# A change to a kernel

A Trainium2 kernel in Tile for eight cores. Each change is traced through the code before it is run; then its result is given, and at the end why.

## The inputs

From the reference program:

~~~python
D_MODEL = 2048
BATCH = 1
SEQ = 256
DEPTH = 2
MIX_WIDTH = D_MODEL
DN_HEADS = 8
DN_HEAD_DIM = 128
DN_WIDTH = DN_HEADS * DN_HEAD_DIM
DN_CHUNK = 64
SHORT_CONV = 4
POOL_WINDOWS = (2, 4, 8, 16)
POOL_GROUPS = len(POOL_WINDOWS)
POOL_WIDTH = MIX_WIDTH - DN_WIDTH
POOL_GROUP_DIM = POOL_WIDTH // POOL_GROUPS
EVEN_IN = 4 * DN_WIDTH + 2 * DN_HEADS + POOL_WIDTH
CONF_WIDTH = D_MODEL
CONF_WIN = 31
D_FF = 4 * D_MODEL
N_EVEN = (DEPTH + 1) // 2
N_ODD = DEPTH // 2
EPS = 1e-6
kernel_name = 'hybrid_deltanet_pool_conformer_trunk'
_drawn_inputs = setup_float32
def setup_float32(seed: int = 0) -> dict:
    key = jax.random.key(0)
    ks = jax.random.split(key, 24)
    f32 = jnp.float32
    def nrm(k, shape, fan_in):
        return jax.random.normal(k, shape, f32) * fan_in ** -0.5
    def gain(k, shape):
        return 1.0 + 0.05 * jax.random.normal(k, shape, f32)
    dt = jnp.exp(jax.random.uniform(ks[9], (N_EVEN, DN_HEADS), f32, math.log(1e-3), math.log(1e-1)))
    return {
        'x': jax.random.normal(ks[0], (BATCH, SEQ, D_MODEL), f32),
        'norm_mix_pre': gain(ks[1], (DEPTH, D_MODEL)),
        'norm_mix_post': gain(ks[2], (DEPTH, D_MODEL)),
        'norm_mlp_pre': gain(ks[3], (DEPTH, D_MODEL)),
        'norm_mlp_post': gain(ks[4], (DEPTH, D_MODEL)),
        'even_w_in': nrm(ks[5], (N_EVEN, D_MODEL, EVEN_IN), D_MODEL),
        'even_conv': nrm(ks[6], (N_EVEN, SHORT_CONV, 3 * DN_WIDTH), SHORT_CONV),
        'even_a_log': jnp.log(jax.random.uniform(ks[8], (N_EVEN, DN_HEADS), f32, 1.0, 16.0)),
        'even_dt_bias': dt + jnp.log(-jnp.expm1(-dt)),
        'even_dn_norm': gain(ks[10], (N_EVEN, DN_HEAD_DIM)),
        'even_pool_w': nrm(ks[11], (N_EVEN, POOL_GROUPS, POOL_GROUP_DIM, POOL_GROUP_DIM), POOL_GROUP_DIM),
        'even_pool_scale': gain(ks[12], (N_EVEN, POOL_WIDTH)),
        'even_w_out': nrm(ks[13], (N_EVEN, MIX_WIDTH, D_MODEL), MIX_WIDTH),
        'odd_w_in': nrm(ks[14], (N_ODD, D_MODEL, 2 * CONF_WIDTH), D_MODEL),
        'odd_dw': nrm(ks[15], (N_ODD, CONF_WIN, CONF_WIDTH), CONF_WIN),
        'odd_dw_b': 0.02 * jax.random.normal(ks[16], (N_ODD, CONF_WIDTH), f32),
        'odd_ln_g': gain(ks[17], (N_ODD, CONF_WIDTH)),
        'odd_ln_b': 0.02 * jax.random.normal(ks[18], (N_ODD, CONF_WIDTH), f32),
        'odd_w_out': nrm(ks[19], (N_ODD, CONF_WIDTH, D_MODEL), CONF_WIDTH),
        'mlp_w_up': nrm(ks[20], (DEPTH, D_MODEL, D_FF), D_MODEL),
        'mlp_w_down': nrm(ks[21], (DEPTH, D_FF, D_MODEL), D_FF),
    }
def setup_float32(seed=0):
    import zlib
    import numpy as np
    out = dict(_drawn_inputs(seed))
    spreads = {}
    factors = {'odd_dw_b': 2.668, 'odd_ln_b': 5.446}
    for name, (base, spread) in spreads.items():
        noise = np.random.default_rng([zlib.crc32(name.encode()), seed]).standard_normal(out[name].shape)
        drawn = base * np.exp(spread * noise) if base else spread * noise
        out[name] = __import__('jax').numpy.asarray(drawn.astype(out[name].dtype))
    for name, factor in factors.items():
        out[name] = (out[name] * factor).astype(out[name].dtype)
    return out
def setup_inputs():
    return {k: jnp.asarray(v).astype(jnp.bfloat16) for k, v in setup_float32(0).items()}
~~~

## The kernel

This version passes the check below. Parts that the changes do not touch are left out, as marked.

~~~python
import numpy as np
import ml_dtypes
from concourse import mybir, bass
A = mybir.ActivationFunctionType
O = mybir.AluOpType
BF = mybir.dt.bfloat16
F32 = mybir.dt.float32
AX = mybir.AxisListType
G8 = [list(range(8))]
ALL = ("core_a", "core_b", "hbm")
PAIR = ("core_a", "core_b")
EPS = 1e-6
D = 2048
def input_shard_spec():
    return {
        "even_pool_w": (None, PAIR, "hbm", None),
        "even_pool_scale": (None, PAIR),
        "odd_dw": (None, None, ALL),
        "odd_dw_b": (None, ALL),
        "odd_ln_g": (None, ALL),
        "odd_ln_b": (None, ALL),
        "odd_w_out": (None, ALL, None),
        "mlp_w_up": (None, None, ALL),
        "mlp_w_down": (None, ALL, None),
    }
def _bf(a):
    return np.ascontiguousarray(a.astype(ml_dtypes.bfloat16))
# ... lines 28 to 54 left out
def kernel(tc, ins, outs):
# ... lines 56 to 62 left out
    V, S, P, T = nc.vector, nc.scalar, nc.gpsimd, nc.tensor
    x, out = ins["x"][0], outs[0][0]
    E = mybir.EngineType
# ... lines 66 to 68 left out
    def wload(dst, src):
        d = nc.sync.dma_start(out=dst, in_=src)
        if len(wdma) >= pace[0]:
            tc.add_manual_dep(d.ins, wdma[-pace[0]].ins.name, mybir.DependencyInfo(mybir.DependencyClass.Sync, mybir.DependencyReason.DATA), reason="pace")
        for g_ in gates:
            tc.add_manual_dep(d.ins, g_.ins.name, mybir.DependencyInfo(mybir.DependencyClass.Sync, mybir.DependencyReason.DATA), reason="pace")
        gates.clear()
        wdma.append(d)
        return d
    from contextlib import ExitStack
    with ExitStack() as es:
# ... lines 80 to 84 left out
        def bank(dt=F32, n=512, tag="mm", bufs=None):
            if tag != "mm":
                bufs = 1
            return pp.tile([128, n], dt, name="ps_" + tag, tag=tag, bufs=bufs) if bufs else pp.tile([128, n], dt, name="ps_" + tag, tag=tag)
        def small(name, n=1, dt=F32):
            return ap.tile([128, n], dt, name=name, tag="sm%d" % n, bufs=12)
        half = cp.tile([128, 8], F32, name="half")
        V.memset(half[:], -0.5)
        epsc = cp.tile([128, 4], F32, name="epsc")
# ... lines 94 to 96 left out
        def powm(dst, src, n=1):
            P.tensor_tensor(out=dst, in0=src, in1=half[:, 0:n], op=O.pow)
        l0 = ExitStack()
        wa = l0.enter_context(tc.sbuf_pool(name="wa", bufs=1))
        ca = cp.tile([128, 256], BF, name="ca")
        nc.sync.dma_start(out=ca[:], in_=ca_d[:, :])
        grow = wa.tile([16, 128], BF, name="grow")
        nc.scalar.dma_start(out=grow[:], in_=ins["norm_mix_pre"][0].rearrange("(k p) -> k p", p=128))
        xh = [ap.tile([128, D], BF, name="xh", tag="send") for _ in range(2)]
# ... lines 106 to 110 left out
        gpre = cp.tile([128, 3, 256], BF, name="gpre")
        gpost = cp.tile([128, 4, 256], BF, name="gpost")
        def gain(eng, dst, k, l):
            eng.dma_start(out=dst, in_=ins[k][l].rearrange("(b c) -> b c", b=8).partition_broadcast(16))
        w_in = ins["even_w_in"][0].rearrange("(k p) f -> p k f", p=128)
        wab = wa.tile([128, 16, 16], BF, name="wab")
        nc.sync.dma_start(out=wab[:], in_=w_in[:, :, 4096:4112])
        wq = [wp.tile([128, 8, 512], BF, name="wq%d" % i, tag="w") for i in range(2)]
        wxo = wp.tile([128, 2, 2048], BF, name="wxo", tag="w")
        wx = wxo[:, 1, :].rearrange("p (k c) -> p k c", k=16)
        def load_q(k0, m):
            wload(wq[k0 // 8][:, :, m * 128:(m + 1) * 128], w_in[:, k0:k0 + 8, bass.ds(pid * 128 + m * 1024, 128)])
        oh = cp.tile([128, 16], F32, name="oh")
# ... lines 124 to 128 left out
        xr = [cp.tile([128, 256], F32, name="xr%d" % h) for h in range(2)]
        xrb = [wa.tile([128, 256], BF, name="xrb%d" % h) for h in range(2)]
        cb = cp.tile([128, cb_np.shape[1]], BF, name="cb")
        wload(cb[:], cb_d[:, :])
        zsel = cb[:, 0:135]
        upper = cb[:, 135:263]
        lev = cb[:, 263:1031].rearrange("p (a s c) -> p a s c", a=2, s=3)
        for h in range(2):
            nc.sync.dma_start(out=xrb[h][:], in_=x[bass.ds(pid * 16 + h * 128, 16), :].rearrange("t (b c) -> (t b) c", b=8))
        for k0 in (0, 8):
            wload(wx[:, k0:k0 + 8, :], w_in[:, k0:k0 + 8, bass.ds(pid * 128 + 4112, 128)])
        for k0 in (0, 8):
            load_q(k0, 2)
        for k0 in (0, 8):
            load_q(k0, 3)
        rows = wa.tile([16, 128], BF, name="rows")
        sel = cp.tile([16, 2], F32, name="sel")
        P.dma_start(out=sel[:], in_=sel_d[bass.ds(pidg, 1), :, :].rearrange("a f c -> f (a c)"))
        for q in (1, 0, 2):
            P.dma_start(out=rows[4 * q:4 * q + 4, :], in_=ins["even_conv"][0][:, bass.ds(pidg * 128 + q * 1024, 128)])
        adt = cp.tile([128, 2, 8], BF, name="adt")
        P.dma_start(out=adt[:, 0, :], in_=ins["even_a_log"][0].partition_broadcast(128))
        P.dma_start(out=adt[:, 1, :], in_=ins["even_dt_bias"][0].partition_broadcast(128))
        ident = ca[:, 0:128]
        ones = cp.tile([128, 128], F32, name="ones")
        V.memset(ones[:], 1.0)
        pq = wa.tile([128, 3, 260], BF, name="pq")
        V.memset(pq[:, :, 0:3], 0.0)
        blk = cp.tile([128, 128], F32, name="blk")
        def exchange(dst, src, pat, kind, stream):
            with tc.collective(replica_groups=G8, shared_outs=[dst], sems=1, stream=stream) as cc:
                inc = cc.remote_dma_broadcast_einops(dst, src, remote_sem=cc.sems[0], **{kind: pat})
                cc.wait_inc(cc.sems[0], inc, acquire=[dst])
        stb = pp.tile([128, 512], F32, name="stb", tag="st", bufs=1)
        def stat(n=1):
            return bank(tag="y")[:, 0:n]
        def warm(us):
            while us > 0:
                T.matmul(stb[:, 0:256], ident, ca[:], start=True, stop=True)
                us -= 0.131
        via = {}
        def gather(h, hb, us=0, after=None):
            fill(us)
            ptr = bank(BF, 1024, "tr")
            for c in range(2):
                T.transpose(ptr[:, c * 128:(c + 1) * 128], hb[:, c * 128:(c + 1) * 128], ident)
            hsn = ap.tile([128, 2, 8, 16], BF, name="hsn", tag="hsn")
            hsns[h] = V.tensor_copy(hsn[:], ptr[:, 0:256].rearrange("p (c t b) -> p c b t", c=2, b=8))
            src = hsn[:].rearrange("p c b t -> p (c b t)")
            if h in via:
                m_, hall, close = via.pop(h)
                m_.send(hall[:], src, "R p f -> S p R f", "repeat")
                if close:
                    m_.close()
            else:
                hall = ap.tile([128, 8, 256], BF, name="hall", tag="hall", bufs=3)
                exchange(hall[:], src, "R p f -> S p R f", "repeat", "h%d" % h)
            if after is not None:
                after()
            hv = hall[:].rearrange("p r (c b t) -> p c b r t", c=2, b=8)
            return lambda k: hv[:, k % 2, k // 2]
        gT = cp.tile([128, 16], F32, name="gT")
        ptr = bank(BF, 1024, "tr")
        T.transpose(ptr[:, 0:16], grow[:], ident[0:16, 0:16])
        V.tensor_scalar(gT[:], ptr[:, 0:16], D ** 0.5, None, O.mult)
        hT = wa.tile([128, 16, 256], BF, name="hT")
        sq4 = small("sq4", 4)
        pts = [None] * 4
        def sq_part(h, c):
            src = xh[h][:, c * 1024:(c + 1) * 1024]
            jx = ap.tile([128, D], BF, name="jx", tag="recv")
            acc = sq4[:, 2 * c + h:2 * c + h + 1]
            if h == 0:
                S.activation(jx[:, 0:1024], src, A.Square, accum_out=acc)
            else:
                V.scalar_tensor_tensor(jx[:, 0:1024], src, 1.0, src, O.mult, O.mult, accum_out=acc)
        sq_part(0, 0)
        for c in range(2):
            for i in (2 * c, 2 * c + 1):
                pts[i] = bank(BF, 1024)
            for h in range(2):
                for k in range(8 * c, 8 * c + 8):
                    T.transpose(pts[k // 4][:, (k % 4) * 256 + h * 128:(k % 4) * 256 + h * 128 + 128], xh[h][:, k * 128:(k + 1) * 128], ident)
            sq_part(1, c)
            for k in range(8 * c, 8 * c + 8):
                src = pts[k // 4][:, (k % 4) * 256:(k % 4) * 256 + 256]
                if k // 4 % 2 == 0:
                    S.activation(hT[:, k, :], src, A.Copy, scale=gT[:, k:k + 1])
                else:
                    V.tensor_scalar(hT[:, k, :], src, gT[:, k:k + 1], None, O.mult)
        identf = cp.tile([128, 128], F32, name="identf")
        sq_part(0, 1)
        rr = small("rr", 2)
        V.scalar_tensor_tensor(rr[:], sq4[:, 0:2], EPS * D, sq4[:, 2:4], O.add, O.add)
        powm(rr[:], rr[:], 2)
        V.tensor_copy(identf[:], ident)
        def hk0(k):
            return hT[:, k, :]
        rowsb = wa.tile([16, 128], BF, name="rowsb")
        nc.scalar.dma_start(out=rowsb[0:1, :], in_=ins["even_dn_norm"][:, :])
# ... lines 229 to 231 left out
        mw = wa.tile([128, 2, 256], BF, name="mw")
        P.dma_start(out=mw[:], in_=mw_d[bass.ds(pidg, 1), :, :].rearrange("a (h p) f -> p (a h) f", p=128))
        pw = wa.tile([128, 256], BF, name="pw")
        P.dma_start(out=pw[:], in_=ins["even_pool_w"][0, 0])
        rows2 = wa.tile([64, 128], BF, name="rows2")
# ... lines 237 to 244 left out
        wo = wp.tile([128, 2, D], BF, name="wo", tag="w")
# ... lines 246 to 249 left out
        def load_mlp(l):
            wu = ins["mlp_w_up"][l].rearrange("(k p) f -> p k f", p=128)
            wd = ins["mlp_w_down"][l].rearrange("(k p) f -> p k f", p=128)
            up = [wp.tile([128, 4, 1024], BF, name="wup", tag="w") for _ in range(4)]
            dn = [wp.tile([128, 2, D], BF, name="wdn", tag="w") for _ in range(4)]
            todo = [(up[k // 4][:, k % 4, :], wu[:, k, :]) for k in range(16)]
            for c in (slice(0, 1024), slice(1024, 2048)):
                todo += [(dn[k // 2][:, k % 2, c], wd[:, k, c]) for k in range(8)]
            def load(n, *after):
                gates.extend(after)
                for _ in range(min(n, len(todo))):
                    wload(*todo.pop(0))
            return up, dn, load
        F, Q, recvs, hsns = [], [], {}, {}
        def fill(us):
            while us > 0 and F:
                try:
                    us -= next(F[0])
                except StopIteration:
                    F.pop(0)
        def drain():
            fill(1e9)
        def run(g):
            for _ in g:
                pass
        def side(n):
            for _ in range(min(n, len(Q))):
                Q.pop(0)()
        vt = cp.tile([128, 24], F32, name="vt")
# ... lines 279 to 281 left out
        dconv = wa.tile([128, 12, 128], BF, name="dconv")
        def mkconv(m, act=False):
            for n in range(4 * m, 4 * m + 4):
                if act:
                    S.activation(dconv[:, n, :], ident, A.Copy, scale=vt[:, n:n + 1])
                    continue
                V.tensor_scalar(dconv[:, n, :], ident, vt[:, n:n + 1], None, O.mult)
        dr = wa.tile([128, 2, 128], F32, name="dr", tag="gb")
# ... lines 290 to 292 left out
        prm = wa.tile([128, 2, 8], F32, name="prm")
# ... lines 294 to 299 left out
        abs_ = wa.tile([16, 256], F32, name="abs_")
        pm = {}
        def proj(m, k):
            if m not in pm:
                pm[m] = bank()
            T.matmul(pm[m][:, 0:256], wq[k // 8][:, k % 8, m * 128:(m + 1) * 128], hk0(k), start=k == 0, stop=k == 15)
# ... lines 306 to 317 left out
        rb = wa.tile([128, 256], F32, name="rb")
        triu = cp.tile([128, 128], F32, name="triu")
# ... lines 320 to 335 left out
        gb = wa.tile([128, 2, 128], F32, name="gb", tag="gb")
# ... lines 337 to 341 left out
        em = wa.tile([128, 2, 2, 128], F32, name="em")
        egc = small("egc", 4)
        eu = wa.tile([128, 2, 128], F32, name="eu")
        qkv = wa.tile([128, 3, 256], BF, name="qkv")
        ktok = wa.tile([128, 3, 2, 128], BF, name="ktok")
# ... lines 347 to 351 left out
        dgs, kqs, at, attn, TU, a2s, vbs, kxs = [], [], [], [], [], [], [], []
        def conv(m):
            pcv[m] = bank()
            for j in range(4):
                T.matmul(pcv[m][:, 0:256], dconv[:, m * 4 + j, :], pq[:, m, j:j + 256], start=j == 0, stop=j == 3)
        def act(m):
            tnh = wa.tile([128, 256], F32, name="tnh", tag="tnh", bufs=2)
            S.activation(tnh[:], pcv[m][:, 0:256], A.Tanh, scale=0.5)
            V.scalar_tensor_tensor(qkv[:, m, :], tnh[:], 1.0, pcv[m][:, 0:256], O.add, O.mult)
        def tok(m):
            ptk = bank(BF, 1024, "tr")
            for h in range(2):
                T.transpose(ptk[:, h * 128:(h + 1) * 128], qkv[:, m, h * 128:(h + 1) * 128], ident)
            V.tensor_copy(ktok[:, m].rearrange("p h c -> p (h c)"), ptk[:, 0:256])
            if m < 2:
                for h in range(2):
                    j1 = wa.tile([128, 128], BF, name="j1", tag="j1", bufs=2)
                    S.activation(j1[:], ptk[:, h * 128:(h + 1) * 128], A.Square, accum_out=ssk[:, 2 * m + h:2 * m + h + 1])
                V.tensor_scalar(rk[:, 2 * m:2 * m + 2], ssk[:, 2 * m:2 * m + 2], 4 * EPS, None, O.add)
                powm(rk[:, 2 * m:2 * m + 2], rk[:, 2 * m:2 * m + 2], 2)
        def q_dg():
            V.tensor_scalar(qgs[:], rk[:, 1:2], egc[:, 1:2], 128.0 ** -0.5, O.mult, O.mult)
            for h in range(2):
                V.tensor_scalar(dgs[h][:, 2, :], ident, rk[:, h:h + 1], 128.0 ** -0.5, O.mult, O.mult)
            V.tensor_scalar(dgs[1][:, 3, :], ident, qgs[:], None, O.mult)
        def q_part():
            pk = bank(tag="y")
            for h, cs in ((0, slice(0, 128)), (1, slice(128, 384))):
                n = 1 + h
                T.matmul(pk[:, cs], ktok[:, 0, h, :], dgs[h][:, 2:2 + n, :].rearrange("p a f -> p (a f)"), start=True, stop=True)
                S.activation(kqs[h][:, 2:2 + n, :].rearrange("p a f -> p (a f)"), pk[:, cs], A.Copy)
        def q_part2():
            pkk = bank(tag="y")
            for h in range(2):
                T.matmul(pkk[:, h * 128:(h + 1) * 128], kqs[h][:, 0, :], kqs[h][:, 2, :], start=True, stop=True)
            atn = wa.tile([128, 2, 128], BF, name="atn")
            V.tensor_tensor(out=atn[:].rearrange("p h f -> p (h f)"), in0=pkk[:, 0:256], in1=eu[:].rearrange("p h f -> p (h f)"), op=O.mult)
            attn.extend([atn[:, 0, :], atn[:, 1, :]])
        def k_exp(h):
            kx = wa.tile([128, 128], BF, name="kx", tag="kx", bufs=2)
            if h == 0:
                V.tensor_scalar(kx[:], ktok[:, 1, 0, :], rk[:, 2:3], egc[:, 2:3], O.mult, O.mult)
            else:
                V.tensor_scalar(kx[:], ktok[:, 1, 1, :], bk[:, 1:2], egc[:, 1:2], O.mult, O.mult)
            kxs.append(kx)
        def v_beta(h):
            vb = wa.tile([128, 128], BF, name="vb", tag="vb", bufs=2)
            V.tensor_scalar(vb[:], ktok[:, 2, h, :], beta[:, h:h + 1], 0.5, O.mult, O.mult)
            vbs.append(vb)
        pZ = [None]
        def projx(k):
            if k == 0:
                pZ[0] = bank()
            T.matmul(pZ[0][:, 0:256], wx[:, k, :], hk0(k), start=k == 0, stop=k == 15)
        def projz(k):
            if k == 0:
                pZ.append(bank())
            T.matmul(pZ[1][:, 0:256], wq[k // 8][:, k % 8, 384:512], hk0(k), start=k == 0, stop=k == 15)
        xp = wa.tile([128, 2, 128], BF, name="xp")
        xpf = wa.tile([128, 256], BF, name="xpf")
        pooled = wa.tile([128, 256], BF, name="pooled")
        oy = wa.tile([128, 3, 256], BF, name="oy")
        def pj(f, lo, hi):
            for k in range(lo, hi):
                f(k)
                yield 0.131
        def gen_rest():
            pq0, pv0 = (lambda k: proj(0, k)), (lambda k: proj(2, k))
            yield from pj(pq0, 0, 16)
            V.tensor_tensor(out=pq[:, 0, 3:259], in0=pm[0][:, 0:256], in1=rb[:], op=O.mult)
# ... lines 422 to 451 left out
            ppool = bank(tag="y")
            T.matmul(ppool[:, 0:256], xp[:, 0, :], mw[:, 0, :], start=True, stop=False)
            T.matmul(ppool[:, 128:256], xp[:, 1, :], mw[:, 1, 128:256], start=False, stop=True)
            S.activation(pooled[:], ppool[:, 0:256], A.Copy)
            yield 0.2
# ... lines 457 to 470 left out
        def evac(h, dst, src):
            if h == 0:
                return S.activation(dst, src, A.Copy)
            return V.tensor_copy(dst, src)
        F.append(gen_rest())
        fill(0.5)
        ptr = bank(BF, 1024, "tr")
        T.transpose(ptr[:, 0:9], rowsb[0:9, :], ident[0:9, 0:9])
# ... lines 479 to 482 left out
        V.tensor_copy(vt[:, 12:21], ptr[:, 0:9])
        fill(1.0)
        tok(1)
        mkconv(2, True)
# ... lines 487 to 493 left out
        def mkem(h):
            V.tensor_scalar(em[:, h, 0, :], pgr[:, h * 128:(h + 1) * 128], gc[:, h:h + 1], 0.0, O.subtract, O.min)
            V.tensor_scalar(em[:, h, 1, :], pgr[:, h * 128:(h + 1) * 128], gc[:, h:h + 1], 0.0, O.subtract, O.max)
            S.activation(em[:, h, 0, :], em[:, h, 0, :], A.Exp)
            S.activation(em[:, h, 1, :], em[:, h, 1, :], A.Exp, scale=-1.0)
        mkem(0)
        fill(1.0)
        V.tensor_tensor(out=bk[:], in0=rk[:, 2:4], in1=beta[:], op=O.mult)
        for h in range(2):
            dg = wa.tile([128, 4, 128], BF, name="dg", tag="dg", bufs=2)
            V.tensor_scalar(dg[:, 0, :], ident, rk[:, 2 + h:3 + h], None, O.mult)
            V.tensor_scalar(dg[:, 1, :], ident, bk[:, h:h + 1], None, O.mult)
            dgs.append(dg)
        for h in range(2):
            dg = dgs[h]
            pk = bank()
            T.matmul(pk[:, 0:256], ktok[:, 1, h, :], dg[:, 0:2, :].rearrange("p a f -> p (a f)"), start=True, stop=True)
            kq = wa.tile([128, 4, 128], BF, name="kq", tag="kq", bufs=2)
            evac(h, kq[:, 0:2, :].rearrange("p a f -> p (a f)"), pk[:, 0:256])
            kqs.append(kq)
            if h == 0:
                mkem(1)
        S.activation(egc[:, 0:2], gc[:, 0:2], A.Exp)
        S.activation(egc[:, 2:3], gc[:, 0:1], A.Exp, scale=-1.0, bias=gc[:, 2:3])
        fill(0.5)
        for h in range(2):
            kq = kqs[h]
# ... lines 521 to 523 left out
            a2 = wa.tile([128, 2, 128], BF, name="a2", tag="a2", bufs=2)
            V.tensor_tensor(out=a2[:].rearrange("p a f -> p (a f)"), in0=pkk[:, 0:256], in1=em[:, h].rearrange("p a f -> p (a f)"), op=O.mult)
            a2s.append(a2)
            lm = wa.tile([128, 2, 3, 128], BF, name="lm", tag="lm", bufs=2)
            V.tensor_tensor(out=lm[:, :, 0, :], in0=lev[:, :, 0, :], in1=a2[:], op=O.mult)
            tu = wa.tile([128, 2, 128], BF, name="tu", tag="tu", bufs=4)
            V.tensor_tensor(out=tu[:], in0=ident.unsqueeze(1).broadcast_to([128, 2, 128]), in1=lm[:, ::-1, 0, :], op=O.add)
            V.tensor_tensor(out=lm[:, :, 1, :], in0=lev[:, :, 1, :], in1=a2[:], op=O.mult)
            at.append(lm)
            TU.append(tu)
        for h in range(2):
            P.tensor_tensor(out=at[h][:, :, 2, :], in0=lev[:, :, 2, :], in1=a2s[h][:], op=O.mult)
        P.tensor_tensor(out=eu[:], in0=em[:, :, 0, :], in1=upper.unsqueeze(1).broadcast_to([128, 2, 128]), op=O.mult)
        fill(0.8)
        hops = [0]
        def hop():
            hops[0] += 1
            fill(0.6)
        for s in (1, 2):
            X, X2, Z, XV = [None] * 2, [None] * 2, [None] * 2, [None] * 2
            for h in range(2):
# ... lines 545 to 549 left out
                X[h] = wa.tile([128, 2, 128], BF, name="X", tag="X", bufs=2)
                evac(h, X[h][:].rearrange("p a f -> p (a f)"), p1[:, 0:256])
            hop()
            for h in range(2):
# ... lines 554 to 557 left out
                T.matmul(p1[:, 128:256], x_, xt_, start=True, stop=True)
                T.matmul(p1[:, 256:384], ident, Tm, start=True, stop=False)
                T.matmul(p1[:, 256:384], xt_, Tm, start=False, stop=True)
                X2[h] = wa.tile([128, 3, 128], BF, name="X2", tag="X2", bufs=2)
                evac(h, X2[h][:].rearrange("p a f -> p (a f)"), p1[:, 0:384])
            hop()
            for h in range(2):
                x2, x2t, z = X2[h][:, 0, :], X2[h][:, 1, :], X2[h][:, 2, :]
                p1 = bank()
                T.matmul(p1[:, 0:128], x2, x2t, start=True, stop=True)
                T.matmul(p1[:, 128:256], ident, z, start=True, stop=False)
                T.matmul(p1[:, 128:256], x2t, z, start=False, stop=True)
                XV[h] = wa.tile([128, 2, 128], BF, name="XV", tag="XV", bufs=2)
                evac(h, XV[h][:].rearrange("p a f -> p (a f)"), p1[:, 0:256])
            hop()
            for h in range(2):
                x4t, vv = XV[h][:, 0, :], XV[h][:, 1, :]
                p1 = bank()
                T.matmul(p1[:, 128:256], vv, ident, start=True, stop=False)
                T.matmul(p1[:, 128:256], vv, x4t, start=False, stop=True)
                tu = wa.tile([128, 2, 128], BF, name="tu", tag="tu", bufs=4)
                if s == 1:
                    T.matmul(p1[:, 0:128], ident, vv, start=True, stop=False)
                    T.matmul(p1[:, 0:128], x4t, vv, start=False, stop=True)
                    evac(h, tu[:].rearrange("p a f -> p (a f)"), p1[:, 0:256])
                else:
# ... lines 584 to 591 left out
        def w_pool(h):
            wps[h] = []
            for n in range(4):
                wps[h].append(bank())
                for c in range(2):
                    T.matmul(wps[h][n][:], oy[:, 1 + c, h * 128:(h + 1) * 128], wo[:, c, n * 512:(n + 1) * 512], start=c == 0, stop=False)
                    yield 0.263
        class Multi:
            def __init__(self, stream, outs, n):
                self.cx = tc.collective(replica_groups=G8, shared_outs=outs, sems=n, stream=stream)
                self.cc = self.cx.__enter__()
                self.n, self.pend = 0, []
            def send(self, dst, src, pat, kind, prio=1):
                sem = self.cc.sems[self.n]
                self.pend.append((sem, self.cc.remote_dma_broadcast_einops(dst, src, remote_sem=sem, **{kind: pat}), dst, prio))
                self.n += 1
            def a2a(self, recv, send, c0, c1):
                self.send(recv[:, c0:c1], send[:, c0:c1], "R (S p) f -> S (R p) f", "rearrange")
            def wait(self):
                for sem, inc, dst, _ in sorted(self.pend, key=lambda q: q[3]):
                    self.cc.wait_inc(sem, inc, acquire=[dst])
                self.pend.clear()
            def close(self):
                self.wait()
                self.cx.__exit__(None, None, None)
        def new_recv():
            return ap.tile([128, D], BF, name="recv", tag="recv")
        def new_hall():
            return ap.tile([128, 8, 256], BF, name="hall", tag="hall", bufs=3)
        def w_fin(h):
            send = ap.tile([128, D], BF, name="send", tag="send")
            for n in range(4):
                T.matmul(wps[h][n][:], oy[:, 0, h * 128:(h + 1) * 128], wo0[:, n * 512:(n + 1) * 512], start=False, stop=True)
                sent[h] = evac(n % 2, send[:, n * 512:(n + 1) * 512], wps[h][n][:])
                if n % 2:
                    mx.a2a(recvs[h], send, n * 512 - 512, n * 512 + 512)
            if h == 0:
                mx.wait()
        def o_norm(po):
            osq = wa.tile([128, 128], BF, name="osq", tag="osq", bufs=2)
            sso = small("sso")
            S.activation(osq[:], po, A.Square, accum_out=sso[:])
            otk = wa.tile([128, 128], BF, name="otk", tag="otk", bufs=2)
            S.activation(otk[:], po, A.Copy)
            vo = small("vo")
            V.tensor_scalar(vo[:], sso[:], 128 * EPS, None, O.add)
            powm(vo[:], vo[:])
            return otk, vo
        def mkdo(vo):
            if id(vo) in dos:
                return dos[id(vo)]
            do = wa.tile([128, 128], BF, name="do", tag="do", bufs=2)
            V.tensor_scalar(do[:], ident, vo[:], 128.0 ** 0.5, O.mult, O.mult)
            dos[id(vo)] = do
            return do
        dos = {}
        def o_diag(h, otk, vo):
            hs = slice(h * 128, (h + 1) * 128)
            do = mkdo(vo)
            pt = bank(tag="y")
            T.matmul(pt[:, 0:128], otk[:], do[:], start=True, stop=True)
            V.tensor_tensor(out=oy[:, 0, hs], in0=pt[:, 0:128], in1=zg[:, hs], op=O.mult)
        pa = bank()
        T.matmul(pa[:, 0:128], U0, vbs[0][:], start=True, stop=True)
        vn0 = wa.tile([128, 128], BF, name="vn0")
# ... lines 657 to 659 left out
        wTn = wa.tile([128, 128], BF, name="wTn")
        S.activation(wTn[:], pb[:, 0:128], A.Copy, scale=-1.0)
        zt = wa.tile([128, 256], F32, name="zt", tag="tnh", bufs=2)
        zs = wa.tile([128, 256], F32, name="zs", tag="gb")
        F.append(w_pool(0))
        V.tensor_tensor(out=zs[:], in0=pZ[1][:, 0:256], in1=rb[:], op=O.mult)
        S.activation(zt[:], zs[:], A.Tanh, scale=0.5)
        zg = wa.tile([128, 256], F32, name="zg")
        T.matmul(pa[:, 128:256], kxs[0][:], vn0[:], start=True, stop=True)
        st = wa.tile([128, 128], BF, name="st")
# ... lines 670 to 673 left out
        on0 = o_norm(pa[:, 256:384])
        fill(0.5)
        T.matmul(pb[:, 128:256], U1, vbs[1][:], start=True, stop=False)
        T.matmul(pb[:, 128:256], wTn[:], st[:], start=False, stop=True)
        vn1 = wa.tile([128, 128], BF, name="vn1")
        V.tensor_copy(vn1[:], pb[:, 128:256])
        mkdo(on0[1])
        S.activation(blk[:], ca[:, 128:256], A.Copy, scale=1.0 / D)
        fill(0.5)
        T.matmul(pb[:, 256:384], kqs[1][:, 3, :], st[:], start=True, stop=False)
        T.matmul(pb[:, 256:384], attn[1], vn1[:], start=False, stop=True)
        on1 = o_norm(pb[:, 256:384])
        def token_major(h, lhs, rhs_of, ks, split=False, acts=(1, 3), parts=(2, 4)):
            own = split is True
            send = ap.tile([128, D], BF, name="send", tag="send")
            for n in range(4):
                ps = bank()
                if own and n == 1:
                    recvs[h] = new_recv()
                    split = Multi("h%d" % h, [recvs[h][:]], len(parts))
                for i, k in enumerate(ks):
                    T.matmul(ps[:], lhs(k), rhs_of(k)[:, n * 512:(n + 1) * 512], start=i == 0, stop=i == len(ks) - 1)
                    yield 0.263
                if n in acts:
                    sent[h] = S.activation(send[:, n * 512:(n + 1) * 512], ps[:], A.Copy)
                else:
                    V.tensor_copy(send[:, n * 512:(n + 1) * 512], ps[:])
                    side(8)
                if split and n + 1 in parts:
                    split.a2a(recvs[h], send, max([0] + [512 * q for q in parts if q <= n]), n * 512 + 512)
            if split:
                if own:
                    split.close()
                return
            if not pair:
                recv = new_recv()
                exchange(recv[:], send[:], "R (S p) f -> S (R p) f", "rearrange", "h%d" % h)
            else:
                m_, recv = pair.pop(0)
                m_.a2a(recv, send, 0, D)
                m_.wait()
            recvs[h] = recv
        ys, pair = {}, []
        def sum_parts(h, r2=None):
            sum_mm(h)
            sum_sq(h, r2)
        def sum_mm(h, mid=None):
            recv = recvs[h]
            y = bank()
            for j in range(8):
                if j == 6 and mid:
                    mid()
                T.matmul(y[:, 0:256], zsel[:, 7 - j:135 - j], recv[:, j * 256:(j + 1) * 256], start=j == 0, stop=j == 7)
            ys[h] = y
        def sum_sq(h, r2=None):
            y = ys[h]
            jk = ap.tile([128, 256], BF, name="jk", tag="jk")
            ss = small("ss", 4)
            S.activation(jk[:], y[:, 0:256], A.Square, accum_out=ss[:, 0:1], **({} if r2 is None else {'scale': r2[0]}))
            ys[h] = y, ss
        pres = {}
        def norm_pre(h, gi, r2):
            if h not in ys:
                sum_parts(h, r2)
            y, ss = ys.pop(h)
            t = ap.tile([128, 256], F32, name="t", tag="yt")
            V.tensor_tensor(out=t[:], in0=y[:, 0:256], in1=gpost[:, gi, :], op=O.mult)
            if gi == 1:
                jf = ap.tile([128, 256], BF, name="jf", tag="jf", bufs=1)
                V.scalar_tensor_tensor(jf[:], t[:], 2.0, xr[h][:], O.mult, O.mult, accum_out=ss[:, 1:2])
                jk = ap.tile([128, 256], BF, name="jk", tag="jk")
                S.activation(jk[:], t[:], A.Square, accum_out=ss[:, 2:3])
            pres[h] = t, ss, norm_tg(t, gi) if gi == 1 else None
        def norm_tg(t, gi):
            tg = ap.tile([128, 256], F32, name="tg", tag="tg")
            V.tensor_tensor(out=tg[:], in0=t[:], in1=gpre[:, gi, :], op=O.mult)
            return tg
        def reduce_norm(h, gi, r2, mid=None, dst=None, us=1.2, hook=None):
            nst = 3 if gi == 1 else 1
            if h not in pres:
                norm_pre(h, gi, r2)
            t, ss, tg = pres.pop(h)
            fill(1.7 if gi == 1 else 0.5)
            pst = bank(tag="y")
            T.matmul(pst[:, 0:nst], blk[:], ss[:, 0:nst], start=True, stop=True)
            rs = small("rs")
            v = small("v", 4)
            V.tensor_tensor(out=v[:, 0:nst], in0=pst[:, 0:nst], in1=epsc[:, 0:nst], op=O.add)
            powm(rs[:], v[:, 0:1])
            if r2 is not None:
                P.tensor_tensor(out=rs[:], in0=rs[:], in1=r2[0], op=O.mult)
            if mid is not None:
                mid()
            if gi < 3:
                tg = norm_tg(t, gi) if tg is None else tg
                xg = ap.tile([128, 256], F32, name="xg", tag="xg")
                V.tensor_tensor(out=xg[:], in0=xr[h][:], in1=gpre[:, gi, :], op=O.mult)
            if gi == 1:
                qa = small("qa")
                V.scalar_tensor_tensor(qa[:], v[:, 2:3], rs[:], v[:, 1:2], O.mult, O.add)
                v2 = small("v2")
                V.scalar_tensor_tensor(v2[:], qa[:], rs[:], r2[1], O.mult, O.add)
                rn = small("rn")
                V.tensor_scalar(v2[:], v2[:], EPS, None, O.max)
                powm(rn[:], v2[:])
            def update():
                V.scalar_tensor_tensor((dst or xr[h])[:], t[:], rs[:], xr[h][:], O.mult, O.add)
            if gi == 3:
                update()
                return None
            hb = ap.tile([128, 256], BF, name="hb", tag="hb")
            if gi == 1:
                V.scalar_tensor_tensor(tg[:], tg[:], rs[:], xg[:], O.mult, O.add)
                V.tensor_scalar(hb[:], tg[:], rn[:], None, O.mult)
            else:
                V.scalar_tensor_tensor(hb[:], tg[:], rs[:], xg[:], O.mult, O.add)
            if hook is None:
                return gather(h, hb, us, update)
            hk_ = gather(h, hb, us, hook)
            update()
            return hk_
        def mlp_stat(h):
            jk = ap.tile([128, 256], BF, name="jk", tag="jk")
            ss = small("ss")
            S.activation(jk[:], xr[h][:], A.Square, accum_out=ss[:])
            pst = stat()
            T.matmul(pst, blk[:], ss[:], start=True, stop=True)
            vx = ap.tile([128, 2], F32, name="vx", tag="vx", bufs=4)
            V.tensor_scalar(vx[:, 1:2], pst, EPS, None, O.add)
            V.reciprocal(vx[:, 0:1], vx[:, 1:2])
            return vx[:, 0:1], vx[:, 1:2]
        def mlp_up(hk, up, uT):
            for b in range(2):
                ps = bank()
                for m in range(4):
                    mm = 4 * b + m
                    for k in range(16):
                        T.matmul(ps[:, m * 128:(m + 1) * 128], up[k // 4][:, k % 4, mm * 128:(mm + 1) * 128], hk(k), start=k == 0, stop=k == 15)
                        yield 0.066
                for q in range(2):
                    ms = slice(q * 256, q * 256 + 256)
                    rl = ap.tile([128, 256], F32, name="rl", tag="rl")
                    S.activation(rl[:], ps[:, ms], A.Relu)
                    V.tensor_tensor(out=uT[:, 4 * b + 2 * q:4 * b + 2 * q + 2, :].rearrange("p a f -> p (a f)"), in0=rl[:], in1=rl[:], op=O.mult)
                side(8)
        def mlp(h, hk, up, dn, split=False, **kw):
            uT = ap.tile([128, 8, 128], BF, name="uT", tag="uT")
            yield from mlp_up(hk, up, uT)
            yield from token_major(h, lambda k: uT[:, k, :], lambda k: dn[k // 2][:, k % 2, :], range(8), split, **kw)
        drain()
        recvs[0], recvs[1], hl_ = new_recv(), new_recv(), new_hall()
        mx = Multi("h0", [recvs[0][:], recvs[1][:], hl_[:]], 5)
        via[0] = mx, hl_, True
        o_diag(0, *on0)
        w_fin(0)
        load0(4, sent[0])
        F.append(w_pool(1))
        fill(0.6)
        o_diag(1, *on1)
        drain()
# ... lines 834 to 838 left out
        dwt = cp.tile([128, 62], F32, name="dwt")
        T.transpose(ptr[:, 0:62], rows2[0:62, :], ident[0:62, 0:62])
        V.tensor_scalar(dwt[:], ptr[:, 0:62], 0.5, None, O.mult)
        l0.close()
        wb = es.enter_context(tc.sbuf_pool(name="wb", bufs=1, reuse_waits="tile"))
        wi = wb.tile([128, 16, 512], BF, name="wi")
        w_odd = ins["odd_w_in"][0].rearrange("(k p) f -> p k f", p=128)
        wo2 = wb.tile([128, 2, D], BF, name="wo2")
        ddw = wb.tile([128, 62, 128], BF, name="ddw")
        uu = wb.tile([128, 2, 288], BF, name="uu")
        hk, r2 = [None] * 2, [None] * 2
        hk[0] = reduce_norm(0, 0, None, lambda: warm(1.6), us=0)
        load0(4, hsns[0])
        r2[0] = mlp_stat(0)
        warm(0.8)
        hk[1] = reduce_norm(1, 0, None, lambda: F.append(mlp(0, hk[0], up, dn, True)))
        fill(1.0)
        r2[1] = mlp_stat(1)
        load0(10, hsns[1])
        pace[0] = 2
        for e in range(2):
            for q in range(4):
                wload(wi[:, 4 * q:4 * q + 4, e * 256:(e + 1) * 256], w_odd[:, 4 * q:4 * q + 4, bass.ds(pid * 256 + e * 2048, 256)])
        for e in range(2):
            for q in range(2):
                wload(wo2[:, e, q * 1024:(q + 1) * 1024], ins["odd_w_out"][0][e * 128:(e + 1) * 128, q * 1024:(q + 1) * 1024])
        V.memset(uu[:, :, 0:30], 0.0)
        lnh = cp.tile([128, 6], F32, name="lnh")
        V.tensor_scalar(lnh[:, 0:4], vt[:, 15:19], 0.5, None, O.mult)
        V.tensor_scalar(lnh[:, 4:6], vt[:, 15:17], -0.5, None, O.mult)
        for n in range(62):
            if n % 2:
                Q.append(lambda n=n: S.activation(ddw[:, n, :], ident, A.Copy, scale=dwt[:, n:n + 1]))
            else:
                Q.append(lambda n=n: V.tensor_scalar(ddw[:, n, :], ident, dwt[:, n:n + 1], None, O.mult))
        side(16)
        drain()
        F.append(mlp(1, hk[1], up, dn, True))
        fill(3.3)
        hk[0] = reduce_norm(0, 1, r2[0], us=3.4)
        def odd_in(h, hk):
            gate = bank()
            th = ap.tile([128, 256], F32, name="th", tag="th", bufs=1)
            for m in (2, 3, 0, 1):
                ps = gate[:, m * 128 - 256:m * 128 - 128] if m > 1 else bank()[:, 0:128]
                for k in range(16):
                    T.matmul(ps, wi[:, k, m * 128:(m + 1) * 128], hk(k), start=k == 0, stop=k == 15)
                    yield 0.066
                if m == 3:
                    S.activation(th[:], gate[:, 0:256], A.Tanh, scale=0.5)
                if m < 2:
                    V.scalar_tensor_tensor(uu[:, m, 30 + h * 128:158 + h * 128], th[:, m * 128:(m + 1) * 128], 1.0, ps, O.add, O.mult)
        def new_sta():
            return ap.tile([128, 8, 2], F32, name="sta", tag="sta")
        def odd_conv(h, m_, sta):
            pc = bank()
            for e in range(2):
                for j in range(31):
                    T.matmul(pc[:, e * 128:(e + 1) * 128], ddw[:, 2 * j + e, :], uu[:, e, h * 128 + j:h * 128 + j + 128], start=j == 0, stop=j == 30)
                    yield
            cv = ap.tile([128, 2, 128], F32, name="cv", tag="cv")
            sq = ap.tile([128, 2, 128], F32, name="sq", tag="sq", bufs=1)
            for e in range(2):
                S.activation(cv[:, e, :], pc[:, e * 128:(e + 1) * 128], A.Identity, bias=vt[:, 19 + e:20 + e])
                S.activation(sq[:, e, :], pc[:, e * 128:(e + 1) * 128], A.Square, bias=vt[:, 19 + e:20 + e])
            yield
            fill(0.4)
            pst = stat(2)
            for n, src in enumerate((cv, sq)):
                for e in range(2):
                    T.matmul(pst[:, n:n + 1], src[:, e, :], ones[:, 0:1], start=e == 0, stop=e == 1)
            sts = ap.tile([128, 2], F32, name="sts", tag="sts")
            stsi[h] = V.scalar_tensor_tensor(sts[:], pst, 1.0 / D, epsc[:, 2:4], O.mult, O.add)
            m_.send(sta[:], sts[:], "R p f -> S p R f", "repeat", 0)
            for e in range(2):
                V.tensor_scalar(cv[:, e, :], cv[:, e, :], lnh[:, e:e + 1], None, O.mult)
            lnin[h] = cv, sta
        lnin, stsi = {}, {}
        def adv(g, n=99):
            for _ in range(n):
                if next(g, 1):
                    return
        def odd_ln(h, cv, sta, mid=None):
            tot = small("tot", 2)
            V.tensor_reduce(tot[:], sta[:].rearrange("p r s -> p s r"), AX.X, O.add)
            va = small("va")
            V.scalar_tensor_tensor(va[:], tot[:, 0:1], tot[:, 0:1], tot[:, 1:2], O.mult, O.subtract)
            V.tensor_scalar(va[:], va[:], -1.0, EPS, O.mult, O.max)
            rl_ = small("rl_", 2)
            powm(rl_[:, 0:1], va[:])
            V.tensor_tensor(out=rl_[:, 1:2], in0=rl_[:, 0:1], in1=tot[:, 0:1], op=O.mult)
            dd = ap.tile([128, 2, 128], F32, name="dd", tag="dd", bufs=1)
            for n in range(2):
                V.tensor_scalar(dd[:, n, :], identf[:], rl_[:, n:n + 1], None, O.mult)
            if mid is not None:
                mid()
            prb = bank()
            T.matmul(prb[:, 0:256], ones[:], dd[:].rearrange("p a f -> p (a f)"), start=True, stop=True)
            V.tensor_tensor(out=cv[:], in0=cv[:], in1=prb[:, 0:128].unsqueeze(1).broadcast_to([128, 2, 128]), op=O.mult)
            ul = ap.tile([128, 2, 128], BF, name="ul", tag="ul")
            th = ap.tile([128, 2, 128], F32, name="th2", tag="th", bufs=1)
            for e in range(2):
                V.scalar_tensor_tensor(cv[:, e, :], prb[:, 128:256], lnh[:, 4 + e:5 + e], cv[:, e, :], O.mult, O.add)
                S.activation(th[:, e, :], cv[:, e, :], A.Tanh, bias=lnh[:, 2 + e:3 + e])
            for e in range(2):
                V.tensor_scalar(cv[:, e, :], cv[:, e, :], lnh[:, 2 + e:3 + e], None, O.add)
            V.scalar_tensor_tensor(ul[:], th[:], 1.0, cv[:], O.add, O.mult)
            return ul
        def odd_out(h, ul, split=False):
            return token_major(h, lambda k: ul[:, k, :], lambda k: wo2[:, k, :], range(2), split, (1, 3) if h else (1, 2, 3))
        def finish(h):
            hb = ap.tile([128, 256], BF, name="ob", tag="hb")
            if h:
                sum_mm(h, lambda: warm(1.2))
                sum_sq(h, r2[h])
            reduce_norm(h, 3, r2[h], dst=hb)
            fin = ap.tile([128, 8, 256], BF, name="fin", tag="hall", bufs=3)
            dst = out[h * 128:(h + 1) * 128, :].rearrange("(r t) (b c) -> r (t b) c", t=16, b=8).rearrange("r p c -> p r c")
            if h == 0:
                exchange(fin[:], hb[:], "R p f -> S p R f", "repeat", "h%d" % h)
                nc.sync.dma_start(out=dst, in_=fin[:])
                return
            with tc.collective(replica_groups=G8, shared_outs=[fin[:]], sems=2, stream="h1") as cc:
                incs = [cc.remote_dma_broadcast_einops(fin[q:q + 64], hb[q:q + 64, :], remote_sem=cc.sems[q // 64], repeat="R p f -> S p R f") for q in (0, 64)]
                for q in (0, 64):
                    cc.wait_inc(cc.sems[q // 64], incs[q // 64], acquire=[fin[q:q + 64]])
            for q in (0, 64):
                nc.sync.dma_start(out=dst[q:q + 64], in_=fin[q:q + 64])
        up1, dn1, load1 = load_mlp(1)
        pace[0] = 3
        load1(5, hsns[0])
        drain()
        load1(9, sent[1])
        hl_, sta = new_hall(), new_sta()
        mA = Multi("h1", [hl_[:], sta[:]], 2)
        via[1] = mA, hl_, False
        oi = odd_in(0, hk[0])
        adv(oi, 36)
        norm_pre(1, 1, r2[1])
        run(oi)
        cg = odd_conv(0, mA, sta)
        adv(cg, 28)
        hk[1] = reduce_norm(1, 1, r2[1], lambda: adv(cg, 34), us=0, hook=lambda: adv(cg, 1))
        adv(cg)
        load1(8, stsi[0])
        mA.close()
        F.append(odd_in(1, hk[1]))
        warm(1.2)
        u0 = odd_ln(0, *lnin[0], mid=lambda: fill(2.0))
        drain()
        run(odd_out(0, u0, True))
        load1(4, sent[0])
        hl_, sta = new_hall(), new_sta()
        mB = Multi("h0", [hl_[:], sta[:]], 2)
        via[0] = mB, hl_, False
        cg = odd_conv(1, mB, sta)
        adv(cg, 40)
        norm_pre(0, 2, None)
        adv(cg, 8)
        hk[0] = reduce_norm(0, 2, None, lambda: adv(cg, 14), us=0)
        warm(1.3)
        adv(cg)
        load1(6, stsi[1])
        mB.close()
        warm(0.8)
        F.append(mlp(0, hk[0], up1, dn1))
        u1 = odd_ln(1, *lnin[1], mid=lambda: fill(2.0))
        fill(3.2)
        run(odd_out(1, u1, True))
        fill(3.3)
        r2[0] = mlp_stat(0)
        hk[1] = reduce_norm(1, 2, None, us=2.3)
        fill(1.0)
        r2[1] = mlp_stat(1)
        drain()
        F.append(mlp(1, hk[1], up1, dn1, True, parts=(2, 3, 4)))
        fill(3.3)
        finish(0)
        drain()
        finish(1)
~~~

## The check

Each version is built for the chip and then run in the instruction-level simulator with its race detector on. The run must end, and the outputs must be finite and agree with the reference within bounds. A version can fail by a data race, a semaphore race, a deadlock, NaN or inf, wrong values, a read of memory that it has not written, or a refusal by the build. The simulator fills memory that was never written with NaN and refuses most reads of bytes that still belong to an earlier tile. Tile gives a tile its slot at its first write; tiles of one tag take their slots in the order in which the code first writes them, while other ready work may be reordered; a deadlock over slots is found when the kernel is built. The race detector takes semaphore waits and drains, with what follows from them, as order. Queue order serves between TensorE's matmuls and transposes, except in the row-tile case below; on another engine it does not order a compute instruction's write after an earlier compute instruction's read, whatever the distance. It also counts as data races, when nothing orders them, two engines on one PSUM bank and 32-partition quadrant, reads included; two matmuls from different row tiles of one tiling mode into one bank and quadrant; and two Pool instructions in which different Q7 cores both read or both write the same 16 partitions, the cores being counted from each operand's start partition. A wait on an engine's compute instruction covers its earlier compute instructions. Most reads of SBUF or PSUM bytes last written under another tensor's name are refused, padding included.

## Change 1, to the kernel above

~~~diff
--- before.py
+++ after.py
@@ -172,6 +172,8 @@
             ptr = bank(BF, 1024, "tr")
             for c in range(2):
                 T.transpose(ptr[:, c * 128:(c + 1) * 128], hb[:, c * 128:(c + 1) * 128], ident)
+            if after is not None:
+                after()
             hsn = ap.tile([128, 2, 8, 16], BF, name="hsn", tag="hsn")
             hsns[h] = V.tensor_copy(hsn[:], ptr[:, 0:256].rearrange("p (c t b) -> p c b t", c=2, b=8))
             src = hsn[:].rearrange("p c b t -> p (c b t)")
@@ -183,8 +185,6 @@
             else:
                 hall = ap.tile([128, 8, 256], BF, name="hall", tag="hall", bufs=3)
                 exchange(hall[:], src, "R p f -> S p R f", "repeat", "h%d" % h)
-            if after is not None:
-                after()
             hv = hall[:].rearrange("p r (c b t) -> p c b r t", c=2, b=8)
             return lambda k: hv[:, k % 2, k // 2]
         gT = cp.tile([128, 16], F32, name="gT")
@@ -878,7 +878,7 @@
         hk[0] = reduce_norm(0, 1, r2[0], us=3.4)
         def odd_in(h, hk):
             gate = bank()
-            th = ap.tile([128, 256], F32, name="th", tag="th", bufs=1)
+            th = ap.tile([128, 256], F32, name="th", tag="rl")
             for m in (2, 3, 0, 1):
                 ps = gate[:, m * 128 - 256:m * 128 - 128] if m > 1 else bank()[:, 0:128]
                 for k in range(16):
@@ -902,14 +902,13 @@
                 S.activation(cv[:, e, :], pc[:, e * 128:(e + 1) * 128], A.Identity, bias=vt[:, 19 + e:20 + e])
                 S.activation(sq[:, e, :], pc[:, e * 128:(e + 1) * 128], A.Square, bias=vt[:, 19 + e:20 + e])
             yield
-            fill(0.4)
             pst = stat(2)
             for n, src in enumerate((cv, sq)):
                 for e in range(2):
                     T.matmul(pst[:, n:n + 1], src[:, e, :], ones[:, 0:1], start=e == 0, stop=e == 1)
             sts = ap.tile([128, 2], F32, name="sts", tag="sts")
             stsi[h] = V.scalar_tensor_tensor(sts[:], pst, 1.0 / D, epsc[:, 2:4], O.mult, O.add)
-            m_.send(sta[:], sts[:], "R p f -> S p R f", "repeat", 0)
+            m_[0].send(sta[:], sts[:], "R p f -> S p R f", "repeat", 0)
             for e in range(2):
                 V.tensor_scalar(cv[:, e, :], cv[:, e, :], lnh[:, e:e + 1], None, O.mult)
             lnin[h] = cv, sta
@@ -964,6 +963,9 @@
                     cc.wait_inc(cc.sems[q // 64], incs[q // 64], acquire=[fin[q:q + 64]])
             for q in (0, 64):
                 nc.sync.dma_start(out=dst[q:q + 64], in_=fin[q:q + 64])
+        def step(g, n):
+            for _ in range(n):
+                next(g)
         up1, dn1, load1 = load_mlp(1)
         pace[0] = 3
         load1(5, hsns[0])
@@ -973,33 +975,36 @@
         mA = Multi("h1", [hl_[:], sta[:]], 2)
         via[1] = mA, hl_, False
         oi = odd_in(0, hk[0])
-        adv(oi, 36)
+        step(oi, 39)
+        sum_mm(1)
+        step(oi, 14)
+        sum_sq(1, r2[1])
         norm_pre(1, 1, r2[1])
         run(oi)
-        cg = odd_conv(0, mA, sta)
-        adv(cg, 28)
-        hk[1] = reduce_norm(1, 1, r2[1], lambda: adv(cg, 34), us=0, hook=lambda: adv(cg, 1))
-        adv(cg)
+        cg = odd_conv(0, [mA], sta)
+        adv(cg, 9)
+        hk[1] = reduce_norm(1, 1, r2[1], lambda: adv(cg, 42), us=0, hook=lambda: adv(cg))
         load1(8, stsi[0])
         mA.close()
-        F.append(odd_in(1, hk[1]))
-        warm(1.2)
-        u0 = odd_ln(0, *lnin[0], mid=lambda: fill(2.0))
+        oi = odd_in(1, hk[1])
+        F.append(oi)
+        u0 = odd_ln(0, *lnin[0], mid=lambda: fill(2.9))
         drain()
+        mB, sta = [], new_sta()
+        cg = odd_conv(1, mB, sta)
+        adv(cg, 24)
         run(odd_out(0, u0, True))
         load1(4, sent[0])
-        hl_, sta = new_hall(), new_sta()
-        mB = Multi("h0", [hl_[:], sta[:]], 2)
-        via[0] = mB, hl_, False
-        cg = odd_conv(1, mB, sta)
-        adv(cg, 40)
+        hl_ = new_hall()
+        mB.append(Multi("h0", [hl_[:], sta[:]], 2))
+        via[0] = mB[0], hl_, False
+        adv(cg, 39)
         norm_pre(0, 2, None)
-        adv(cg, 8)
-        hk[0] = reduce_norm(0, 2, None, lambda: adv(cg, 14), us=0)
-        warm(1.3)
         adv(cg)
         load1(6, stsi[1])
-        mB.close()
+        hk[0] = reduce_norm(0, 2, None, lambda: warm(1.3), us=0)
+        warm(1.3)
+        mB[0].close()
         warm(0.8)
         F.append(mlp(0, hk[0], up1, dn1))
         u1 = odd_ln(1, *lnin[1], mid=lambda: fill(2.0))
~~~

### Trace

1. The hunks, in order.
- `gather`: `after()` moves from behind the send to just behind the two transposes, ahead of the `hsn` copy. It touches the "tr" bank, `xr[h]`, or whatever a hook runs.
- `odd_in`: `th` goes from tag "th" with `bufs=1` to tag "rl".
- `odd_conv`: `fill(0.4)` is removed, and `m_.send` becomes `m_[0].send`.
- `step(g, n)` is added; it uses a plain `next`.
- Main sequence, half 0: `odd_in(0)` is split 39/14/rest around `sum_mm(1)` and `sum_sq(1)`, and `odd_conv(0)` is split 9/42/rest, with the rest as the hook.
- Main sequence, half 1: `odd_conv(1)` starts before `odd_out(0)`, `mB` becomes a list filled later, and the `sta` send precedes the `hall` send.

2. `gather` with the default `update`. It writes `xr[h]` from `t`, `rs` and `xr[h]`. Does anything between the old and new place need the old `xr`? The `xg` product reads it before `hb` is formed, and the copy and the send touch only `ptr`, `hsn` and `hall`. `mlp_stat` reads `xr` after `reduce_norm` returns in both orders. The values are the same.

3. `gather` with the hook. The only user is `reduce_norm(1, 1, ..., hook=lambda: adv(cg))`. At that moment `ptr` holds the single "tr" bank, unread. Does the hook ask for "tr"? `odd_conv` takes `bank()` for `pc` (already held) and `stat(2)`, which is tag "y". The earlier "y" tile, `pst` in `reduce_norm`, was last read by the `v` addition, which comes earlier in the code. No circular slot wait arises.

4. Counts in `odd_conv`. It yields 62 times after matmuls and once after the evacuations, 63 in all, each a bare `yield` giving None. `adv` goes on while `next(g, 1)` is falsy, so `adv(cg, 9)` runs e=0, j=0..8. The `mid` with 42 reaches 51, which is e=1, j=19. The hook issues the last 11 matmuls, `cv` and `sq`, the 63rd yield, then the statistics, the send and `lnin[0]`, and stops on exhaustion. `stsi[0]` therefore exists before `load1(8, stsi[0])`.

5. `step`. `odd_in` yields 0.066, which is truthy, so the old `adv(oi, 36)` took one step only. The new call takes 39: m=2 (16), m=3 (16), m=0 k=0..6. After `sum_mm(1)`, 14 more take m=0 k=7..15 and m=1 k=0..4, a total of 53 of 64. No StopIteration can come, and `run(oi)` finishes the rest.

6. Is the open m=0 sum harmed by `sum_mm(1)`? The Trainium skill's PSUM page says `first_mm` clears written-bits over its whole bank for the quadrants written. `y = bank()` is a separate tile, hence another bank than the m=0 tile. Live "mm" tiles at the widest point are `gate`, m=0, `y`, m=1, and `gate` is finished once `th` has been formed. The pool's depth is not printed, but `w_pool` holds four such banks at once in the passing code. The sum is safe.

7. `sum_mm(1)` then `sum_sq(1, r2[1])`: the first stores `ys[1] = y`, the second stores the pair. `norm_pre` sees `h in ys`, skips `sum_parts` and unpacks the pair. `recvs[1]` was filled by `mlp(1, ..., True)`, whose `split.close()` ran during `drain()`. The scale `r2[0]` is what `sum_parts` would have passed. ScalarE and VectorE both read bank `y`; Tile orders engines on one bank.

8. Tag "rl". Is a tile of `mlp_up` open across `th`? `mlp(1)` of layer 0 is drained before `odd_in(0)`, and the layer-1 `mlp(0)` is appended after `odd_in(1)` has drained. `th` is [128, 256] F32, the shape of `rl`, so the slot does not grow. "th" now serves only `th2`, whose two uses do not overlap. Every byte `th` reads is written by the Tanh under that name.

9. The removed `fill(0.4)` could only run work in `F`. At both places the preceding `drain()` left `F` empty, so no dependency leaves with it.

10. Semaphores of `mA`. `self.n` is 0 at the `sta` send in the hook, then 1 at the `hall` send after the copy. Formerly the order was reversed. Can a wait be met by the other payload? Each `send` stores its own `sem`, `inc` and `dst`, and `wait` uses those; all eight cores run the same order. Two sends match `n=2`. `mA.close()` waits for both before `hk[1]` or `sta` is read. The pairing is consistent.

11. Half 1. `odd_in(1, hk[1])` is appended after the close. `fill(2.9)` takes 44 steps, which ends in m=0 at k=11, so `prb` is a separate bank beside an open sum. `drain()` completes `uu` up to column 286. Only then does `odd_conv(1)` read columns `128+j` to `256+j`, at most 286: columns up to 157 come from half 0, the others from half 1. No unwritten column is read.

12. `pc` of `odd_conv(1)` stays open over `odd_out(0)`, which takes four `bank()` tiles, each evacuated before the next tiles follow. Does any fifth tile need `pc`'s slot before it frees? The next is `y` in `norm_pre(0, 2, None)`. Before it, `adv(cg, 39)` takes 24 to 63, issuing all matmuls and the four activations that read `pc`. At most one `ps` needs to be live beside `pc`. No cycle.

13. The empty list. `m_[0]` is evaluated only past the 63rd yield. `adv(cg, 24)` and `adv(cg, 39)` stop at 63 exactly, and `mB.append(...)` stands before the second. The final `adv(cg)` finds the entry. `odd_out` opened its own "h0" collective and closed it inside `token_major`, so `mB` opens on that stream afterwards. The earlier `sta` tile's reader, `tot` in `odd_ln(0)`, came earlier. The `sta` send takes semaphore 0, `hall` takes 1, and `mB[0].close()` waits both before `mlp(0, hk[0], ...)`.

14. Loads and other rotations. 5+9+8+4+6 = 32, the length of `todo`, and `stsi[1]` is set before `load1(6, stsi[1])`. `cv` of half 1 is first written after `odd_ln(0)` has used up `cv` of half 0. `warm(1.3)` writes only `stb`, which has its own bank.

15. Weighing. No new operand form appears, and space does not grow. The riskiest new access is the `sta` send through `m_[0]` from a generator started before its collective exists; `mB.append(Multi("h0", [hl_[:], sta[:]], 2))` ahead of `adv(cg, 39)` closes it. Next comes the hook run while "tr" is held, closed by `odd_conv` using only "mm" and "y". No fault was found, so a pass is forecast.

Verdict before the run: it passes the check (chance of passing: 90 in 100).

### Result

The version passed the check.

## Why change 1 passed

A near version deadlocked:

~~~text
concourse.bass_interp.DeadlockException: Deadlock detected!
Tile th2_1754 (needed by I-1756, InstActivation from kernel.py::941) is waiting for a slot of tag 'th' of pool 'ap' (bufs=1); all of that tag's slots are held by th_1703.
If the tiles on a line above must be live at the same time, raise bufs= for their tag or give some of them another tag.
Core 0, ins I-1758, InstActivation from kernel.py::941 deadlocked waiting for instruction I-1756, InstActivation from kernel.py::941 to start in instruction I-1758
Core 0, ins I-1759, InstTensorScalarPtr from kernel.py::943 deadlocked waiting for instruction I-1756, InstActivation from kernel.py::941 to complete in instruction I-1759
[cut]
~~~

From that version to this one:

~~~diff
--- before.py
+++ after.py
@@ -879,5 +879,5 @@
         def odd_in(h, hk):
             gate = bank()
-            th = ap.tile([128, 256], F32, name="th", tag="th", bufs=1)
+            th = ap.tile([128, 256], F32, name="th", tag="rl")
             for m in (2, 3, 0, 1):
                 ps = gate[:, m * 128 - 256:m * 128 - 128] if m > 1 else bank()[:, 0:128]
~~~

The closest place to breaking is the gate tile `th` of `odd_in(1)` during `odd_ln(0)`. `odd_ln` runs `mid` before `prb`, and `mid` is now `fill(2.9)`. At 0.066 a step that is 44 steps of `odd_in(1)`: 32 for m=2 and m=3, then 12 of m=0. The Tanh that first writes `th` comes at the 33rd call, so it is written ahead of `th2`. Its last reader, the m=1 `scalar_tensor_tensor`, is only traced in the later `drain()`. Both tiles are therefore live together.

The near version kept `tag="th", bufs=1` there. Its message says so: `th2_1754` waits for tag 'th', held by `th_1703`. I-1759, a VectorE add in `odd_ln`, waits for I-1756; likely the readers that would free `th_1703` sit behind it. The rule comes from the check and the message: a slot is given at first write, in code order for one tag, and one slot cannot serve two tiles that must overlap.

`tag="rl"` gives `th` another slot. The only other "rl" writers are in `mlp_up`, and `drain()` separates them from both `odd_in` runs. The earlier kernel was safe because `fill(2.0)` took 31 steps, stopping before the Tanh, so `th2` was written first.

On a chip. No chip run of this version is shown, and a pass in the simulator leaves that open.

The trace in hindsight. The forecast was right. Step 8 came nearest: "th" serves only `th2`, and no "rl" tile is open. Step 11 counted the 44 steps, but neither step said that `th` now overlaps `th2`; step 15 named the `sta` send riskiest instead.

False words:
- Step 10, "waits for both", and step 13, "waits both": `cc.wait_inc` only declares the count; this core's later reads and writes of the buffers in `acquire=` wait.
- Step 11, "at most 286": the last column read is 128+30+127 = 285.

Step 6 rested on the unprinted depth of the "mm" banks, which it bounded from the four that `w_pool` holds. The pass settles in the simulator the doubts over banks, the hook while "tr" is held, and the late `mB`.

To carry over. When a change lets a generator advance further inside another function, count its steps to see which tiles it now writes there and where their last reads are traced, then check whether a tile of the same single-slot tag is first written in between.
